# A change to a kernel

A Trainium2 kernel in Tile. Each change is traced through the code before it is run; then its result is given, and at the end why.

## The inputs

From the reference program:

~~~python
D_MODEL = 1024
BATCH = 1
SEQ = 1024
DEPTH = 1
GRID_W = 64
CTX_LEN = 256
D_MIX = D_MODEL
HEAD_DIM = 64
RW_W = D_MIX // 4
RW_H = RW_W // HEAD_DIM
RW_DH = HEAD_DIM
RW_LW = 64
RW_LA = 64
RW_LG = 128
NA_W = D_MIX // 2
NA_H = NA_W // HEAD_DIM
NA_KR = 8
NA_KC = 16
SC_W = D_MIX - RW_W - NA_W
SC_K = 3
PEER_H = 8
PEER_NKEYS = 128
PEER_N = PEER_NKEYS * PEER_NKEYS
PEER_DQ = 256
PEER_TOPK = 16
PEER_CHUNK = 128
NORM_EPS = 1e-6
GN_EPS = 64e-5
NEG_INF = -1e30
IN_SPLITS = (RW_W, RW_W, RW_W, 2 * RW_LW, 2 * RW_LA, RW_LG, NA_W, NA_W, NA_W, SC_W, SC_W, SC_W)
D_IN = sum(IN_SPLITS)
kernel_name = 'hybrid_rwkv7_natten_shortconv_peer_dit'
_drawn_inputs = setup_inputs
def setup_inputs(seed: int = 0) -> dict:
    key = jax.random.key(seed)
    keys = iter(jax.random.split(key, 32))
    nrm = lambda shape, std: std * jax.random.normal(next(keys), shape, jnp.float32)
    L, D = DEPTH, D_MODEL
    return {
        'x': nrm((BATCH, SEQ, D), 1.0),
        'c': nrm((BATCH, D), 1.0),
        'ctx': nrm((BATCH, CTX_LEN, D), 1.0),
        'c_ctx': nrm((D,), 1.0),
        'ada_w': nrm((L, D, 6 * D), 0.5 * D ** -0.5),
        'ada_b': nrm((L, 6 * D), 0.02),
        'norm1_g': 1.0 + nrm((L, D), 0.02),
        'norm2_g': 1.0 + nrm((L, D), 0.02),
        'w_in': nrm((L, D, D_IN), D ** -0.5),
        'rw_w0': jnp.linspace(-5.0, 1.0, RW_W, dtype=jnp.float32) + nrm((L, 2, RW_W), 0.1),
        'rw_w_up': nrm((L, 2, RW_LW, RW_W), 0.5 * RW_LW ** -0.5),
        'rw_a0': nrm((L, 2, RW_W), 0.1),
        'rw_a_up': nrm((L, 2, RW_LA, RW_W), 0.5 * RW_LA ** -0.5),
        'rw_g_up': nrm((L, RW_LG, RW_W), RW_LG ** -0.5),
        'rw_k_k': 0.85 + nrm((L, RW_W), 0.05),
        'rw_k_a': 1.0 + nrm((L, RW_W), 0.05),
        'rw_r_k': nrm((L, RW_H, RW_DH), 0.1),
        'rw_lnx_g': 1.0 + nrm((L, RW_W), 0.02),
        'na_rpb': nrm((L, NA_H, 2 * NA_KR - 1, 2 * NA_KC - 1), 0.1),
        'sc_conv_w': nrm((L, SC_K, SC_W), SC_K ** -0.5),
        'w_out': nrm((L, D_MIX, D), D_MIX ** -0.5),
        'peer_q_w': nrm((L, D, PEER_H * PEER_DQ), D ** -0.5),
        'peer_sub_keys': nrm((L, PEER_H, 2, PEER_NKEYS, PEER_DQ // 2), (PEER_DQ // 2) ** -0.5),
        'peer_u': nrm((L, PEER_N, D), D ** -0.5),
        'peer_v': nrm((L, PEER_N, D), PEER_TOPK ** -0.5),
        'final_g': 1.0 + nrm((D,), 0.02),
    }
def setup_inputs(seed=0):
    import zlib
    import numpy as np
    out = dict(_drawn_inputs(seed))
    spreads = {}
    factors = {'ctx': 2.719,
     'ada_b': 2.822,
     'norm1_g': 6.633,
     'norm2_g': 64.0,
     'rw_w_up': 64.0,
     'rw_a0': 64.0,
     'rw_a_up': 14.946,
     'rw_k_k': 64.0,
     'rw_k_a': 64.0,
     'rw_lnx_g': 64.0,
     'na_rpb': 64.0,
     'final_g': 7.633,
     'c_ctx': 3.387,
     'rw_w0': 8.0,
     'peer_q_w': 3.221,
     'peer_sub_keys': 3.247,
     'peer_u': 3.934,
     'peer_v': 3.206}
    for name, (base, spread) in spreads.items():
        noise = np.random.default_rng([zlib.crc32(name.encode()), seed]).standard_normal(out[name].shape)
        drawn = base * np.exp(spread * noise) if base else spread * noise
        out[name] = jnp.asarray(drawn.astype(out[name].dtype))
    for name, factor in factors.items():
        out[name] = (out[name] * factor).astype(out[name].dtype)
    return out
~~~

## The kernel

This version passes the check below. Parts that the changes do not touch are left out, as marked.

~~~python
import itertools
from contextlib import ExitStack
import numpy as np
import concourse.bass as bass
import concourse.tile as tile
from concourse import mybir
from concourse._compat import with_exitstack
F32 = mybir.dt.float32
F32R = mybir.dt.float32r
BF16 = mybir.dt.bfloat16
I32 = mybir.dt.int32
U32 = mybir.dt.uint32
AF = mybir.ActivationFunctionType
OP = mybir.AluOpType
AX = mybir.AxisListType
P = 128
D = 1024
KD = D // P
TC = 256
TL = 1024
T = TC + TL
TBLK = ((0, 256), (256, 512), (768, 512))
LBLK = ((256, 512), (768, 512))
NCH = T // 64
E05 = float(np.exp(np.float32(-0.5)))
(C_ID, C_ONE, C_BD) = range(3)
(C_S0, C_I0, C_S1, C_I1, C_L16, C_L32, C_STK, C_M16, C_X0, C_X1) = range(10)
NCST = 13
GTILES = (0, 6, 7)
DTILES = (1, 2, 3, 4, 5)
GT, NG = len(GTILES), len(GTILES) * P
TD = len(DTILES) * P
GROUPS = ((0, 256), (256, 512), (768, 256))
DBLK = ((0, 256), (256, 384))
EB, VB = 4, 7
PACE = dict(b1=(80, 60), g1=(30, 60), u=460)
@with_exitstack
def hybrid_kernel(ctx: ExitStack, tc: tile.TileContext, A: dict, out: bass.AP, dbg=None):
    nc = tc.nc
    dbg = dbg or {}
    def tap(name, ap):
        if name in dbg:
            nc.sync.dma_start(dbg[name], ap)
    def pool(name, bufs=1, side="left"):
        return tc.tile_pool(name=name, bufs=bufs, side=side, reuse_waits="tile")
    def ppool(name):
        return tc.tile_pool(name=name, bufs=1, space=bass.MemoryType.PSUM, reuse_waits="tile")
    const = ctx.enter_context(pool("const"))
    dram = ctx.enter_context(tc.tile_pool(name="dram", bufs=1, space=bass.MemoryType.DRAM))
    def cload(name, shape, src):
        t = const.tile(shape, F32, tag=name, name=name)
        nc.sync.dma_start(t, src)
        return t
    d_k = dram.tile([P, 2, T], F32, name="d_k")
    d_kk = dram.tile([P, 2, T], F32, name="d_kk")
    d_r = dram.tile([P, 2, TL], F32, name="d_r")
    d_lw = dram.tile([P, T], F32, name="d_lw")
    d_la = dram.tile([P, T], F32, name="d_la")
    d_gt = dram.tile([P, 2, TL], F32, name="d_gt")
    d_v = dram.tile([T, 256], F32, name="d_v")
    d_q = dram.tile([P, 4, TL], F32, name="d_q")
    d_kn = dram.tile([P, 4, T], F32, name="d_kn")
    d_vn = dram.tile([T, 512], F32, name="d_vn")
    d_y = dram.tile([P, KD, TL], F32, name="d_y")
    d_ys = dram.tile([P, 2, 16, 64], F32, name="d_ys")
    d_x1 = dram.tile([TL, D], F32, name="d_x1")
    d_h2 = dram.tile([NG, D], F32, name="d_h2")
    d_ht = dram.tile([P, KD, P], F32, name="d_ht")
    d_u = dram.tile([P, 2, TL], F32, name="d_u")
    d_zb = dram.tile([P, 2, TL], F32, name="d_zb")
    d_h = dram.tile([P, KD, T], F32, name="d_h")
    d_ge = dram.tile([P * P, TD], F32, name="d_ge")
    d_g = dram.tile([P * P, TD], F32, name="d_g")
    st_w = ExitStack()
    W = [st_w.enter_context(pool("wst", 2, "right"))]
    WT = [W[0], ("w", "wh", "wl"), 2]
    st_n = ExitStack()
    sq = st_n.enter_context(pool("sq", 2, "right"))
    cc = cload("cc", [P, KD, 2], A["cc"])
    crl = W[0].tile([P, D], F32, name="crl", bufs=1)
    crc = sq.tile([P, D], F32, name="crc", bufs=1)
    nc.sync.dma_start(crl, A["c_rows"][:, 0, :])
    nc.sync.dma_start(crc, A["c_rows"][:, 1, :])
    cst2 = cload("cst2", [P, 3, P], A["cst"][:, 0:3, :])
    ident, ones, onbd = cst2[:, 0, :], cst2[:, 1, :], cst2[:, 2, :]
    ab = cload("ab", [P, 48], A["ada_b"])
    n1g = cload("n1g", [P, KD], A["norm1_g"])
    xts = []
    for t0, n in TBLK:
        xts.append(sq.tile([P, KD, n], F32, name=f"xt{t0}", bufs=1))
    nc.sync.dma_start(xts[0], A["xT"][:, :, 0:TC])
    modT = const.tile([P, 48, 2], F32, name="modT")
    epst = {}
    def eps_tile(v):
        if v not in epst:
            epst[v] = const.tile([P, 1], F32, name=f"eps{len(epst)}")
            nc.vector.memset(epst[v], v)
        return epst[v]
    for v_ in (1e-6, 1e-12, 64e-5):
        eps_tile(v_)
    def rsqrt(pl, dst, ms, n, eps, scale, tag, get=None):
        get = get or (lambda nm: pl.tile([P, n], F32, tag=nm, name=nm, bufs=1))
        y, t = get(tag + "y")[:, :n], get(tag + "t")[:, :n]
        nc.scalar.activation(y, ms, AF.Ln, bias=eps_tile(eps), scale=scale)
        nc.scalar.activation(y, y, AF.Exp, scale=-0.5)
        nc.scalar.activation(t, y, AF.Square)
        nc.vector.scalar_tensor_tensor(t, ms, eps / scale, t, op0=OP.add, op1=OP.mult)
        nc.vector.scalar_tensor_tensor(t, t, -0.5 * scale, y, op0=OP.mult, op1=OP.mult)
        nc.vector.scalar_tensor_tensor(dst, y, 1.5, t, op0=OP.mult, op1=OP.add)
    def mm3(ps, lt, rt, start, stop):
        (lh_, ll_), (rh_, rl_) = lt, rt
        nc.tensor.matmul(ps, lh_, rh_, start=start, stop=False)
        nc.tensor.matmul(ps, lh_, rl_, start=False, stop=False)
        nc.tensor.matmul(ps, ll_, rh_, start=False, stop=stop)
    scc = const.tile([P, KD, 2], F32, name="scc")
    nc.scalar.activation(scc, cc, AF.Tanh, scale=0.5)
    nc.vector.tensor_scalar(scc, scc, 0.5, 0.5, op0=OP.mult, op1=OP.add)
    nc.vector.tensor_mul(scc, scc, cc)
    st_p = ExitStack()
    pw1 = st_p.enter_context(ppool("pw1"))
    NBANK = {"ra": 3, "rb": 2, "ch": 1, "pj": 2}
    def drain(gen):
        for _ in gen:
            pass
    def bank(name, tag):
        return pw1.tile([P, 512], F32, tag=tag, name=name, bufs=NBANK[tag])
    HB = {}
    NWB = 2
    def new_h(blk, i):
        for nm in ("hbh", "hbl"):
            HB[nm] = [W[0].tile([P, 512], F32R, tag=f"{nm}{k}", name=f"{nm}{k}_{blk[0]}{i}", bufs=1) for k in range(KD)]
    def split_h(k, x_, n):
        h1 = HB["hbh"][k][:, :n]
        nc.scalar.copy(h1, x_)
        nc.gpsimd.tensor_tensor(HB["hbl"][k][:, :n], x_, h1.bitcast(F32), op=OP.subtract)
    def load_h(t0, n, i):
        new_h((t0, n), i)
        for k2 in range(KD // 2):
            hf = WT[0].tile([P, 2, 512], F32, tag=WT[1][0], name=f"hf{k2}_{t0}{i}", bufs=NWB)[:, :, :n]
            nc.sync.dma_start(hf, d_h[:, 2 * k2:2 * k2 + 2, t0:t0 + n])
            for j in range(2):
                split_h(2 * k2 + j, hf[:, j, :], n)
    def load_w(m):
        w = WT[0].tile([P, KD, P], F32, tag=WT[1][0], name=f"w{m}", bufs=NWB)
        nc.sync.dma_start(w, A["w_in"][:, m])
        return w
    def split_w(w, name):
        wh = WT[0].tile([P, KD, P], F32R, tag=WT[1][1], name=f"wh{name}", bufs=WT[2])
        nc.scalar.copy(wh, w)
        wl = WT[0].tile([P, KD, P], F32R, tag=WT[1][2], name=f"wl{name}", bufs=WT[2])
        nc.vector.tensor_tensor(wl, w, wh.bitcast(F32), op=OP.subtract)
        return wh, wl
    def sumsq(b):
        n = TBLK[b][1]
        ps = bank(f"ss{b}", "pj")[:, :n]
        for k in range(KD):
            x2 = sq.tile([P, 512], F32, tag="x2", name=f"x2_{b}{k}", bufs=3)[:, :n]
            nc.scalar.activation(x2, xts[b][:, k, :], AF.Square)
            nc.tensor.matmul(ps, ones, x2, start=k == 0, stop=k == KD - 1)
        return ps
    def silu_rows(c_, t):
        nc.scalar.activation(t, c_, AF.Tanh, scale=0.5)
        nc.vector.tensor_scalar(t, t, 0.5, 0.5, op0=OP.mult, op1=OP.add)
        nc.vector.tensor_mul(c_, c_, t)
        return c_
    def ada_rows(pl, m, scbs, bufs):
        w = pl.tile([P, 2, D], F32, tag="awT", name=f"awT{m}", bufs=bufs)
        i = m if m < 8 else m - 8
        nc.sync.dma_start(w, A["ada_wT"][i:i + 2].rearrange("a p d -> p a d"))
        for a in range(2):
            for j, scb in enumerate(scbs):
                o_ = pl.tile([P, D], F32, tag="awo", name=f"awo{m}{a}{j}", bufs=2) if j + 1 < len(scbs) else w[:, a, :]
                nc.vector.tensor_tensor_reduce(o_, w[:, a, :], scb, 1.0, 0.0, OP.mult, OP.add, modT[:, m + a, j:j + 1])
    ss = [sumsq(0)]
    scbs = [silu_rows(c_, sq.tile([P, D], F32, tag="awo", name=f"ct{j}", bufs=2)) for j, c_ in enumerate((crl, crc))]
    for m in range(8, 16, 2):
        w = sq.tile([P, 2, KD, P], F32, tag="aw", name=f"aw{m}", bufs=4)
# ... lines 178 to 187 left out
    sc1 = const.tile([P, KD, 2], F32, name="sc1")
    nc.vector.scalar_tensor_tensor(sc1, modT[:, 8:16, :], 1.0,
                                   n1g.unsqueeze(2).to_broadcast([P, KD, 2]), op0=OP.add, op1=OP.mult)
    def normed(b):
        (t0, n), j, x_ = TBLK[b], int(b == 0), xts[b]
        r_ = sq.tile([P, n], F32, name=f"rst{b}", bufs=1)
        rsqrt(sq, r_, ss[b], n, 1e-6, 1.0 / D, f"rn{n}")
        for k in range(KD):
            nc.vector.tensor_mul(x_[:, k, :], x_[:, k, :], r_)
            nc.scalar.activation(x_[:, k, :], x_[:, k, :], AF.Identity, bias=modT[:, k, j:j + 1], scale=sc1[:, k, j:j + 1])
            if b == 0:
                split_h(k, x_[:, k, :], n)
        nc.sync.dma_start(d_h[:, :, t0:t0 + n], x_)
# ... lines 201 to 219 left out
    def proj(m, blk, evac):
        wh, wl = split_w(wpre.pop(0) if wpre else load_w(m), m)
        t0, n = blk
        ps = bank(f"pj{m}_{t0}", "pj")
        for k in range(KD):
            mm3(ps[:, :n], (wh[:, k, :], wl[:, k, :]), (HB["hbh"][k][:, :n], HB["hbl"][k][:, :n]), k == 0, k == KD - 1)
        return evac(ps[:, :n], t0, n)
    def stg(name):
        return W[0].tile([P, 512], F32, tag="stg", name=name, bufs=4)
    def spill(dst, off=0, func=None, scale=1.0):
        def f(ps, t0, n):
            s = stg(f"sg{t0}")[:, :n]
            if func is None and scale == 1.0:
                ev = nc.scalar.copy(s, ps)
            else:
                ev = nc.scalar.activation(s, ps, func or AF.Copy, scale=scale)
            nc.scalar.dma_start(dst[:, t0 - off:t0 - off + n], s)
            return ev
        return f
    def spill_tok(dst, c0):
        def f(ps, t0, n):
            s = stg(f"st{t0}")[:, :n]
            nc.scalar.copy(s, ps)
            pt = bank(f"ptk{c0}{t0}", "pj")
            for j in range(n // P):
                nc.tensor.transpose(pt[:, j * P:(j + 1) * P], s[:, j * P:(j + 1) * P], ident)
            s2 = stg(f"st2{t0}")[:, :n]
            ev = nc.scalar.copy(s2, pt[:, :n])
            nc.scalar.dma_start(dst[t0:t0 + n, c0:c0 + P].rearrange("(j p) c -> p j c", p=P),
                                s2.rearrange("p (j c) -> p j c", c=P))
            return ev
        return f
    def kev(h):
        def f(ps, t0, n):
            s = stg(f"ks{h}{t0}")[:, :n]
            nc.scalar.copy(s, ps)
            nc.scalar.dma_start(d_k[:, h, t0:t0 + n], s)
            s2 = stg(f"k2{h}{t0}")[:, :n]
            nc.scalar.activation(s2, s, AF.Square, scale=kkt[:, h:h + 1])
            pn = bank(f"kn{h}{t0}", "pj")
            nc.tensor.matmul(pn[:, :n], onbd, s2, start=True, stop=True)
            rs = stg(f"kr{h}{t0}")[:, :n]
            rsqrt(W[0], rs, pn[:, :n], n, 1e-12, 1.0, f"kn{n}", stg)
            nc.vector.scalar_tensor_tensor(rs, s, kkt[:, h:h + 1], rs, op0=OP.mult, op1=OP.mult)
            nc.sync.dma_start(d_kk[:, h, t0:t0 + n], rs)
        return f
    def gev(ps, t0, n):
        s = stg(f"sg{t0}")
        nc.scalar.activation(s, ps, AF.Tanh, scale=0.5)
        nc.vector.tensor_scalar(s, s, 0.5, 0.5, op0=OP.mult, op1=OP.add)
        for h in range(2):
            pg = bank(f"pg{h}{t0}", "pj")
            nc.tensor.matmul(pg, gup[:, h * P:(h + 1) * P], s, start=True, stop=True)
            s2 = stg(f"gt{h}{t0}")
            nc.scalar.copy(s2, pg)
            nc.scalar.dma_start(d_gt[:, h, t0 - TC:t0 - TC + n], s2)
    def rwkv_inputs(blk):
        proj(6, blk, spill(d_lw, func=AF.Tanh))
        proj(7, blk, spill(d_la))
        for h in range(2):
            proj(2 + h, blk, kev(h))
            proj(4 + h, blk, spill_tok(d_v, h * P))
        if blk[0]:
            for h in range(2):
                proj(h, blk, spill(d_r[:, h, :], TC))
            proj(8, blk, gev)
    def more_ada(n):
        for m in itertools.islice(left, n):
            w = WT[0].tile([P, D], F32, tag=WT[1][0], name=f"awT{m}", bufs=NWB)
            nc.sync.dma_start(w, A["ada_wT"][m - 8])
            nc.vector.tensor_tensor_reduce(w, w, crl, 1.0, 0.0, OP.mult, OP.add, modT[:, m, 0:1])
    def conv_inputs(blk):
        for i in range(2):
            zc = stg(f"zc{i}{blk[0]}")
            yield proj(23 + i, blk, lambda ps, t0, n, zc=zc: nc.scalar.copy(zc, ps))
            def uev(ps, t0, n, i=i, zc=zc):
                ev = nc.vector.tensor_mul(zc, ps, zc)
                nc.sync.dma_start(d_u[:, i, t0 - TC:t0 - TC + n], zc)
                return ev
            yield proj(25 + i, blk, uev)
            yield proj(21 + i, blk, spill(d_zb[:, i, :], TC))
    def head_inputs(blk, na=0):
        for i in range(4):
            more_ada(na)
            yield proj(13 + i, blk, spill(d_kn[:, i, :]))
            yield proj(17 + i, blk, spill_tok(d_vn, i * P))
            if blk[0]:
                more_ada(na)
                yield proj(9 + i, blk, spill(d_q[:, i, :], TC, scale=0.125))
    rwkv_inputs(TBLK[0])
    st_c = ExitStack()
    cw = st_c.enter_context(pool("cw"))
    cst = cw.tile([P, NCST - 3, P], F32, name="cst")
    nc.sync.dma_start(cst, A["cst"][:, 3:, :])
    zt = cw.tile([P, P], F32, name="zt")
    nc.vector.memset(zt, 0.0)
    wup = cw.tile([P, 4, P], F32, name="wup")
    aup = cw.tile([P, 4, P], F32, name="aup")
    nc.sync.dma_start(wup, A["rw_w_up"])
    nc.sync.dma_start(aup, A["rw_a_up"])
    hb = cw.tile([P, 8], F32, name="hb")
    nc.vector.tensor_scalar_mul(hb[:, 0:4], w0t, 0.5)
    nc.vector.tensor_scalar_mul(hb[:, 4:8], a0t, 0.5)
    d1 = cw.tile([P, 4, 65], F32, name="d1")
# ... lines 324 to 334 left out
    RN = {}
    def rot(name, shape, n):
        if name not in RN:
            ts = [cw.tile(shape, F32, name=f"{name}{i}") for i in range(n)]
            for t in ts:
                nc.vector.memset(t, 0.0)
            RN[name] = [ts, 0]
        r = RN[name]
        r[1] += 1
        return r[0][(r[1] - 1) % n]
    def bdv(t):
        return t.rearrange("p c (a b) -> p c a b", a=2)
    def v4(ap):
        return ap.rearrange("p (c t) -> p c t", t=64)
    def b2(ap):
        return ap.unsqueeze(2).to_broadcast([P, 4, 2, 64])
    dgz = d_g.rearrange("(p a) t -> p (a t)", p=P)
    zfill = []
    SYNC = mybir.DependencyInfo(mybir.DependencyClass.Sync, mybir.DependencyReason.DATA)
    def batch(step, d):
        g = 0 if step == 0 else (step if d == 0 else 5 - step)
        c0, t0, lat = 4 * g, 256 * g, g > 0
        last = g in seen
        if lat:
            seen.add(g)
        if last:
            bo = gp.tile([P, 2, 4], F32, tag="bo", name=f"bo{g}", bufs=2)
            tl = t0 - TC
        S = [None, None]
        Y = gp.tile([P, 8, 16], F32, tag="Y", name=f"Y_{step}{d}", bufs=2)
        E16 = gp.tile([P, 8, 16], F32, tag="E16", name=f"E16_{step}{d}", bufs=2)
        lwt = gp.tile([P, 2, 256], F32, tag="lwt", name=f"lwt{step}{d}", bufs=1)
        nc.sync.dma_start(lwt[:, 0, :], d_lw[:, t0:t0 + 256])
        nc.sync.dma_start(lwt[:, 1, :], d_la[:, t0:t0 + 256])
        for h in range(2):
            ci = 2 * d + h
            def gt(name, shape, bufs=1, h=h):
                return gp.tile(shape, F32, tag=name, name=f"{name}_{step}{d}{h}", bufs=bufs)
# ... lines 373 to 398 left out
            for _ in range(2 if step else 0):
                zs = P * TD // 32
                zi = len(zfill) * zs
                zf = nc.scalar.dma_start(dgz[:, zi:zi + zs].rearrange("p (a b) -> p a b", b=P),
                                       zt.unsqueeze(1).to_broadcast([P, zs // P, P]))
                tc.add_manual_dep(zf.ins, first.ins.name, SYNC, reason="one at a time")
# ... lines 405 to 422 left out
            pe, pi = gt("pe", [P, 4, 65]), gt("pi", [P, 4, 65])
            sl = slice(None, None, 1 if d == 0 else -1)
            fl = lambda t_: t_.rearrange("p c t -> p (c t)")[:, sl]
            nc.vector.tensor_tensor_scan(fl(pe), fl(de), d1, 0.0, OP.mult, OP.add)
            nc.vector.tensor_tensor_scan(fl(pi), fl(di), d1, 0.0, OP.mult, OP.add)
            inc, exc, inv = pe[:, :, 1 - d:65 - d], pe[:, :, d:64 + d], pi[:, :, 1 - d:65 - d]
            tot = pe[:, :, 64:65] if d == 0 else pe[:, :, 0:1]
            nb, kd = v4(gt("x2", [P, 256])), v4(gt("x4", [P, 256]))
            nc.vector.scalar_tensor_tensor(nb, kk, -1.0, at, op0=OP.mult, op1=OP.mult)
# ... lines 432 to 448 left out
            p1, p2 = bank(f"p1_{step}{ci}", "ra"), bank(f"p2_{step}{ci}", "ra")
            o_ = 0 if lat else 64
            for lhs, pp_ in ((bb, p1), (kb, p2)):
                for u in range(4):
# ... lines 453 to 456 left out
            def m4(i):
                return cst[:, i, :].rearrange("p (a b) -> p a b", a=2).unsqueeze(1).to_broadcast([P, 4, 2, 64])
            mS, mI = m4(C_S0 if d == 0 else C_S1), m4(C_I0 if d == 0 else C_I1)
            E, lk = gt("E", [P, 4, P], 3), gt("lk", [P, 4, P])
            bn, gk = gt("bn", [P, 4, 256], 4), gt("gk", [P, 4, P], 4)
            def msk(dst, src, m):
                nc.vector.tensor_mul(bdv(dst), src.unsqueeze(2).to_broadcast([P, 4, 2, 64]), m)
            ex = v4(gt("q", [P, 256]))
            nc.vector.tensor_mul(ex, p1v[:, :, 1, :], cst[:, C_X0 if d == 0 else C_X1, 0:64].unsqueeze(1).to_broadcast([P, 4, 64]))
            nc.vector.tensor_reduce(E16[:, 4 * h:4 * h + 4, :], ex.rearrange("p u (b c) -> p u c b", c=16), op=OP.add, axis=AX.X)
            msk(E, p1v[:, :, 1, :], mS)
# ... lines 468 to 481 left out
            nc.scalar.copy(rx[:, :, P:], ps[:, :256].rearrange("p (c b) -> p c b", c=4))
            S[h] = dict(E=E, bn=bn, gk=gk, kt=kt, rx=rx, krd=krd, vS=vS, gt=gt)
        nc.vector.tensor_copy(Y, id16.unsqueeze(1).to_broadcast([P, 8, 16]))
        yb = gp.tile([P, 8, 16], F32, tag="yb", name=f"yb_{step}{d}", bufs=1)
        for r in (range(15, 0, -1) if d == 0 else range(0, 15)):
            nc.vector.stream_shuffle(yb.rearrange("p a b -> p (a b)"), Y.rearrange("p a b -> p (a b)"),
                                     [16 * (i // 16) + r for i in range(32)])
            nc.vector.tensor_mul(yb, yb, E16[:, :, r:r + 1].to_broadcast([P, 8, 16]))
            nc.vector.tensor_add(Y, Y, yb)
        for h in range(2):
            s, ci = S[h], 2 * d + h
            gt = s["gt"]
            XT = gt("XT", [P, 4, P], 2)
# ... lines 495 to 500 left out
            X = gt("X", [P, 4, P], 2)
# ... lines 502 to 531 left out
        for h in range(2):
            s, ci = S[h], 2 * d + h
            pr = rot("pr", [P, 4, 256], 2)
            na_ = 2 if lat else 1
            for u2 in range(2):
                ps = bank(f"pr_{step}{ci}{u2}", "rb")
# ... lines 538 to 547 left out
            s["pr"] = pr
        ych = bank(f"yc_{step}{d}", "ch") if lat else None
        mch = bank(f"mc_{step}{d}", "rb")
        for i in range(4):
            for h in range(2):
                s, ci = S[h], 2 * d + h
                u = i if d == 0 else 3 - i
                v_, x2_ = s["vS"][:, u, :], s["x12"][:, u, P:]
                M = Mst.get(ci)
                if step < 4 or i < 3:
                    pm = mch[:, h * 256 + u * 64:h * 256 + u * 64 + 64]
                    nc.tensor.matmul(pm, s["kt"][:, u, :], v_, start=True, stop=False)
                    nc.tensor.matmul(pm, s["bn"][:, u, 0:P], x2_, start=False, stop=M is None)
                    if M is not None:
                        nc.tensor.matmul(pm, s["pr"][:, u, 0:P], M, start=False, stop=True)
                    Mn = gp.tile([P, 64], F32, tag=f"M{ci}", name=f"M_{step}{ci}{i}", bufs=2)
                    nc.scalar.copy(Mn, pm)
                    Mst[ci] = Mn
                if lat:
# ... lines 567 to 569 left out
                    nc.tensor.matmul(py, s["pr"][:, u, P:], M, start=False, stop=True)
        if not lat:
            return
        y = gp.tile([P, 2, 4, 64], F32, tag="y", name=f"y{step}{d}", bufs=1)
        src = ych.rearrange("p (h c b) -> p h c b", h=2, c=4)
        if not last:
            nc.scalar.copy(y, src)
            nc.scalar.dma_start(d_ys[:, :, c0 - 4:c0, :], y)
            return
        gs = gp.tile([P, 2, 256], F32, tag="gs", name=f"gs{g}", bufs=1)
# ... lines 580 to 584 left out
        st_ = gp.tile([P, 4, 8], F32, tag="st", name=f"st{g}", bufs=1)
# ... lines 586 to 590 left out
        y2 = gp.tile([P, 4, P], F32, tag="pm", name=f"ysq{g}", bufs=1).rearrange("p c (a b) -> p (c a) b", a=2)
# ... lines 592 to 630 left out
    with pool("cv", 1, "right") as cvp:
        for i in range(2):
            u, zb = cvp.tile([P, TL + 2], F32, tag="cu", name=f"cu{i}"), cvp.tile([P, TL], F32, tag="cz", name=f"cz{i}")
# ... lines 634 to 637 left out
            s_ = cvp.tile([P, TL], F32, tag="cs", name=f"cs{i}")
# ... lines 639 to 643 left out
    def attend(na, qbs, w0, w1, tags, nbuf):
        q0, nq, nk = qbs[0] * P, len(qbs) * P, TC + w1 - w0
        yns = [na.tile([P, 512], F32, tag=f"yn{i}", name=f"yn{qb}", bufs=1) for i, qb in enumerate(qbs)]
        ns = TC + (640 if any(4 <= 2 * qb <= 10 for qb in qbs) else 512)
        for hd in range(8):
            f, half = divmod(hd, 2)
            if not half:
                vN, fs = na.tile([P, nk // P, P], F32, tag="vN", name=f"vN{f}{q0}", bufs=2), slice(f * P, (f + 1) * P)
# ... lines 652 to 654 left out
            kd = na.tile([P, nk], F32, tag="kd", name=f"kd{hd}{q0}", bufs=1)
            kh = na.tile([P, nk], F32R, tag="kh", name=f"kh{hd}{q0}", bufs=nbuf[3])
            qd = na.tile([P, nq], F32, tag="qd", name=f"qd{hd}{q0}", bufs=nbuf[3])
            qs = na.tile([P, nq], F32R, tag="qs", name=f"qs{hd}{q0}", bufs=nbuf[3])
# ... lines 659 to 664 left out
            kl = na.tile([P, nk], F32R, tag="kl", name=f"kl{hd}{q0}", bufs=nbuf[3])
# ... lines 666 to 669 left out
            for i, qb in enumerate(qbs):
                r = 2 * qb
                inner = 4 <= r <= 10
                k0, nw = ((r - 4) * 64, 640) if inner else ((0, 512) if r < 4 else (512, 512))
                if inner:
                    if bin_ is None:
                        bin_ = na.tile([P, 640], F32, tag="bin", name=f"bin{hd}{qb}", bufs=nbuf[2])
                        nc.sync.dma_start(bin_, A["rpbm"][hd].rearrange("p a b -> p (a b)"))
                    bi = bin_
                else:
                    bi = na.tile([P, 512], F32, tag="bi", name=f"bi{hd}{qb}", bufs=2)
# ... lines 681 to 683 left out
                s = na.tile([P, ns], F32, tag="s", name=f"s{hd}{qb}", bufs=nbuf[0])
                m2 = na.tile([P, 8], F32, tag="m2", name=f"m2{hd}{qb}", bufs=3)
# ... lines 686 to 703 left out
                pT = na.tile([P, ns // P, P], F32, tag="pT", name=f"pT{hd}{qb}", bufs=nbuf[1])
                for j0 in range(0, nb_, 4):
                    jn = min(4, nb_ - j0)
                    ps = bank(f"pt{hd}{qb}{j0}", tags[1])
                    for j in range(jn):
                        nc.tensor.transpose(ps[:, j * P:(j + 1) * P], s[:, (j0 + j) * P:(j0 + j + 1) * P], ident)
                    dst = pT[:, j0:j0 + jn, :].rearrange("p a b -> p (a b)")
                    if j0 == 0:
                        nc.scalar.copy(dst, ps[:, :jn * P])
                    else:
                        nc.vector.tensor_copy(dst, ps[:, :jn * P])
                po = bank(f"po{hd}{qb}", tags[2])
                for j in range(nb_):
                    vt_ = j if j < 2 else j + (k0 - w0) // P
                    nc.tensor.matmul(po[:, :64], pT[:, j, :], vN[:, vt_, half * 64:(half + 1) * 64], start=j == 0, stop=j == nb_ - 1)
                yield nc.vector.tensor_scalar_mul(yns[i][:, hd * 64:(hd + 1) * 64], po[:, :64], m2[:, 7:8])
            if half:
                for i0 in range(0, len(qbs), 4):
                    n_ = min(4, len(qbs) - i0)
                    ps = bank(f"yt{f}{q0}{i0}", tags[1])
                    for i in range(n_):
                        nc.tensor.transpose(ps[:, i * P:(i + 1) * P], yns[i0 + i][:, f * P:(f + 1) * P], ident)
                    yt = na.tile([P, 4 * P], F32, tag="yt", name=f"yt{f}{q0}{i0}", bufs=1)[:, :n_ * P]
                    nc.scalar.copy(yt, ps[:, :n_ * P])
                    nc.scalar.dma_start(d_y[:, 2 + f, q0 + i0 * P:q0 + (i0 + n_) * P], yt)
    NEG = -3.0e38
# ... lines 730 to 735 left out
    idx = ip.tile([P, 8, P], I32, name="idx")
    gate = ip.tile([P, 8, P], F32, name="gate")
    sc2 = ip.tile([P, KD], F32, name="sc2")
    nc.vector.scalar_tensor_tensor(sc2, modT[:, 32:40, 0], 1.0, n2g, op0=OP.add, op1=OP.mult)
    tcol = ip.tile([P, 8], F32, name="tcol")
    nc.gpsimd.iota(tcol, pattern=[[P, 8]], base=0, channel_multiplier=1, allow_small_or_imprecise_dtypes=True)
    iota = ip.tile([P, 16], BF16, name="iota")
# ... lines 743 to 745 left out
    def paced(ins):
        if pace[0] is not None:
            tc.add_manual_dep(ins.ins, pace[0].ins.name, SYNC, reason="in step with the products")
        return ins
    def group(gi, tp_, eng):
        f0, n = GROUPS[gi]
        nt = n // P
        x1 = tp_.tile([P, KD, n], F32, tag="x1", name=f"x1_{gi}")
# ... lines 754 to 756 left out
        else:
            ah = tp_.tile([P, KD, n], F32R, tag="ah", name=f"ah{gi}")
            al = tp_.tile([P, KD, n], F32R, tag="al", name=f"al{gi}")
        for k in (2, 3, 4, 6, 7, 0, 1, 5):
            yk = tp_.tile([P, n], F32, tag="yk", name=f"yk{gi}{k}", bufs=3)
# ... lines 762 to 764 left out
        for m in range(KD):
            wh, wl = split(du, A["w_out"][:, m], [P, KD, P], "u", f"wo{gi}{m}", 3, eng)
            ps = bank(f"o{gi}{m}", "rb")[:, :n]
            for i, k in enumerate((2, 3, 4, 6, 7, 0, 1, 5)):
                mm3(ps, (wh[:, k, :], wl[:, k, :]), (ah[:, k, :], al[:, k, :]), i == 0, i == KD - 1)
            yield nc.vector.scalar_tensor_tensor(x1[:, m, :], ps, modT[:, 16 + m, 0:1], x1[:, m, :], op0=OP.mult, op1=OP.add)
        def to_rows(dst, t0, nt):
            for tt in range(nt):
                for q in range(2):
                    ps = bank(f"xt{gi}{tt}{q}", "ra")
                    for j in range(4):
                        nc.tensor.transpose(ps[:, j * P:(j + 1) * P], x1[:, q * 4 + j, tt * P:(tt + 1) * P], ident)
                    xr = tp_.tile([P, 512], F32, tag="xr", name=f"xr{gi}{tt}{q}", bufs=2)
                    nc.scalar.copy(xr, ps)
                    nc.scalar.dma_start(dst[t0 + tt * P:t0 + (tt + 1) * P, q * 512:(q + 1) * 512], xr)
        pq = bank(f"s2{gi}", "ra")[:, :n]
        for k in range(KD):
            x2 = tp_.tile([P, n], F32, tag="yk", name=f"x2n{gi}{k}", bufs=3)
# ... lines 783 to 785 left out
        r2 = tp_.tile([P, n], F32, tag="r2", name=f"r2{gi}")
        rsqrt(tp_, r2, pq, n, 1e-6, 1.0 / D, "rn2", lambda nm: tp_.tile([P, n], F32, tag=f"yk", name=f"{nm}{gi}", bufs=3))
        if gi != 1:
            ah = tp_.tile([P, KD, n], F32R, tag="ah", name=f"hh{gi}")
            al = tp_.tile([P, KD, n], F32R, tag="al", name=f"hl{gi}")
# ... lines 791 to 800 left out
        for hp2 in range(16):
# ... lines 802 to 805 left out
            keys = tp_.tile([P, P], F32, tag="keys", name=f"keys{gi}{hp2}", bufs=2)
            nc.sync.dma_start(keys, A["keysT"][hp2])
            qh = tp_.tile([P, n], F32, tag="qh", name=f"qh{gi}{hp2}", bufs=2)
# ... lines 809 to 812 left out
            so = tp_.tile([P, n], F32, tag="so", name=f"so{gi}{hp2}", bufs=3)
            ev = nc.scalar.copy(so, ps[:, :n])
            for tt in range(nt):
                top_keys(f0 // P + tt, hp2, so[:, tt * P:(tt + 1) * P])
            yield ev
    tops = {}
    def top_keys(tt, hp2, s_):
        if hp2 == 0:
            tops[tt] = (tk.tile([P, 16, 16], F32, tag="tv", name=f"tv{tt}", bufs=6), tk.tile([P, 16, 16], U32, tag="ti", name=f"ti{tt}", bufs=6))
        tv, ti = tops[tt]
        nc.vector.max(tv[:, hp2, 0:8], s_)
        nc.vector.max_index(ti[:, hp2, 0:8], tv[:, hp2, 0:8], s_)
        nc.vector.match_replace(s_, tv[:, hp2, 0:8], s_, NEG)
        nc.vector.max(tv[:, hp2, 8:16], s_)
        nc.vector.max_index(ti[:, hp2, 8:16], tv[:, hp2, 8:16], s_)
    def topk(tt):
        tv, ti = tops[tt]
        tf = tk.tile([P, 8, 2, 16], BF16, tag="tf", name=f"tf{tt}")
# ... lines 831 to 833 left out
        cand = tk.tile([P, 8, 50], F32, tag="cand", name=f"cand{tt}")
        cpos = 0
        for i0, i1 in ((0, 1), (1, 2), (2, 3), (3, 4), (4, 5), (5, 8), (8, 16)):
            ni, nj = i1 - i0, 16 // (i0 + 1) if i0 < 8 else 1
            dst = cand[:, :, cpos:cpos + ni * nj].rearrange("p h (i j) -> p h i j", j=nj)
            nc.vector.tensor_add(dst, a_[:, :, i0:i1].unsqueeze(3).to_broadcast([P, 8, ni, nj]),
                                 b_[:, :, 0:nj].unsqueeze(2).to_broadcast([P, 8, ni, nj]))
            cpos += ni * nj
        ts_ = tk.tile([P, 8, 16], F32, tag="ts", name=f"ts{tt}")
        tpx = tk.tile([P, 8, 16], U32, tag="tpx", name=f"tpx{tt}")
        for h in range(8):
# ... lines 845 to 849 left out
            nc.vector.max_index(tpx[:, h, 8:16], ts_[:, h, 8:16], s_)
            yield
        pf = tk.tile([P, P], BF16, tag="pf", name=f"pf{tt}")
        nc.scalar.copy(pf, tpx.rearrange("p a b -> p (a b)"))
        pb = tk.tile([P, 2, P], BF16, tag="pb", name=f"pb{tt}")
# ... lines 855 to 858 left out
        for s0, w_ in zip(starts[1:], widths[1:]):
            e_ = tk.tile([P, P], BF16, tag="e_", name=f"e{tt}{s0}", bufs=2)
            nc.vector.tensor_scalar(e_, pf, float(s0), None, op0=OP.is_ge)
            nc.vector.scalar_tensor_tensor(pb[:, 1, :], e_, -float(w_), pb[:, 1, :], op0=OP.mult, op1=OP.add)
            nc.vector.tensor_add(pb[:, 0, :], pb[:, 0, :], e_)
        yield
        ij = tk.tile([P, 2, 8, 16], F32, tag="ij", name=f"ij{tt}")
        for s in range(2):
            eq = tk.tile([P, P, 16], BF16, tag="eq", name=f"eq{tt}{s}")
# ... lines 868 to 871 left out
            nc.vector.tensor_reduce(ij[:, s], e4, op=OP.add, axis=AX.X)
            yield
        i_, j_ = (ij[:, s].rearrange("p a b -> p (a b)") for s in range(2))
        if tt in GTILES:
            nc.vector.scalar_tensor_tensor(idx[:, tt, :], i_, 128.0, j_, op0=OP.mult, op1=OP.add)
        else:
            nc.vector.scalar_tensor_tensor(i_, i_, 128.0, j_, op0=OP.mult, op1=OP.add)
            nc.vector.tensor_scalar(idx[:, tt, :], i_, float(TD), tcol[:, DTILES.index(tt):DTILES.index(tt) + 1], op0=OP.mult, op1=OP.add)
# ... lines 880 to 882 left out
        gs = tk.tile([P, 8], F32, tag="gs", name=f"gs{tt}")
# ... lines 884 to 888 left out
    def scatter(tt):
        prev, mine = zfill, []
        for h in range(8):
            cur = []
            for s in range(16 * h, 16 * h + 16):
# ... lines 894 to 899 left out
                for c in prev:
                    tc.add_manual_dep(st.ins, c.ins.name, SYNC, reason="sums of the heads in turn")
                cur.append(st)
                yield
            prev = cur
            mine += cur
        scats.extend(mine)
        last_scat.extend(prev)
    def split(pl, src, shape, tag, name, bufs, eng):
        w = pl.tile(shape, F32, tag=tag, name=name, bufs=2)
        nc.sync.dma_start(w, src)
        wh = pl.tile(shape, F32R, tag=tag + "h", name=name + "h", bufs=bufs)
        nc.scalar.copy(wh, w)
        wl = pl.tile(shape, F32R, tag=tag + "l", name=name + "l", bufs=bufs)
        eng.tensor_tensor(wl, w, wh.bitcast(F32), op=OP.subtract)
        return wh, wl
# ... lines 916 to 920 left out
    WT[:] = du, ("u", "uh", "ul"), 3
    with pool("tp") as tp_:
        drain(group(0, tp_, nc.gpsimd))
    g2b = ex.tile([P, D], F32, name="g2b")
    for q in range(2):
        ps = bank(f"g2{q}", "pj")
        for j in range(4):
            k = q * 4 + j
            dg = ex.tile([P, P], F32, tag="dg", name=f"dgx{k}")
            nc.vector.tensor_scalar_mul(dg, ident, modT[:, 40 + k, 0:1])
            nc.tensor.matmul(ps[:, j * P:(j + 1) * P], ones, dg, start=True, stop=True)
        nc.scalar.copy(g2b[:, q * 512:(q + 1) * 512], ps)
    UVB, AHEAD = 7, 4
    def finish(tt, *parts):
        x1r, fg, acc = (ex.tile([P, D], F32, tag="uv", name=f"{n_}{tt}", bufs=UVB) for n_ in ("x1r", "fg", "fin"))
        nc.sync.dma_start(x1r, d_x1[tt * P:(tt + 1) * P, :])
        nc.sync.dma_start(fg, A["final_g"])
        for q, part in enumerate(parts):
            d_ = slice(q * 512, (q + 1) * 512)
            nc.vector.tensor_mul(acc[:, d_], part, g2b[:, d_])
        nc.vector.tensor_add(acc, acc, x1r)
        sm = ex.tile([P, 2], F32, tag="sm", name=f"sm{tt}", bufs=2)
        nc.scalar.activation(x1r, acc, AF.Square, accum_out=sm[:, 0:1])
        rsqrt(ex, sm[:, 1:2], sm[:, 0:1], 1, 1e-6, 1.0 / D, "fn")
        nc.vector.scalar_tensor_tensor(acc, acc, sm[:, 1:2], fg, op0=OP.mult, op1=OP.mult)
        nc.sync.dma_start(out[tt * P:(tt + 1) * P, :], acc)
    def rows(tab, tt, use):
        q = []
        for s in range(P):
            r = ex.tile([P, D], F32, tag="uv", name=f"r{tab[5:]}{tt}_{s}", bufs=UVB)
            paced(nc.gpsimd.indirect_dma_start(out=r, out_offset=None, in_=A[tab],
                                               in_offset=bass.IndirectOffsetOnAxis(ap=idx[:, tt, s:s + 1], axis=0)))
            q.append(r)
            if len(q) > AHEAD:
                use(s - AHEAD, q.pop(0))
            yield
        for i in range(AHEAD):
            use(P - AHEAD + i, q.pop(0))
    def gathered():
        for i, tt in enumerate(GTILES):
            while tt not in sorted_:
                next(srt)
            h2 = ex.tile([P, D], F32, tag="h2", name=f"h2_{tt}")
            nc.sync.dma_start(h2, d_h2[i * P:(i + 1) * P, :])
            act = ex.tile([P, P], F32, tag="act", name=f"act{tt}", bufs=2)
            yield from rows("peer_u", tt, lambda s, u: nc.vector.tensor_tensor_reduce(
                u, u, h2, 1.0, 0.0, OP.mult, OP.add, act[:, s:s + 1]))
            w = ex.tile([P, P], F32, tag="gw", name=f"gw{tt}", bufs=2)
            nc.scalar.activation(w, act, AF.Gelu_apprx_tanh)
            nc.vector.tensor_mul(w, w, gate[:, tt, :])
            acc = ex.tile([P, D], F32, tag="acc", name=f"acc{tt}")
            def add(s, v):
                if s == 0:
                    nc.vector.tensor_scalar_mul(acc, v, w[:, 0:1])
                else:
                    nc.vector.scalar_tensor_tensor(acc, v, w[:, s:s + 1], acc, op0=OP.mult, op1=OP.add)
            yield from rows("peer_v", tt, add)
            finish(tt, acc[:, :512], acc[:, 512:])
    gat = gathered()
    done = [0]
    def advance(n):
        while done[0] < n:
            done[0] += 1
            next(gat, None)
    def sorts():
        for tt in range(8):
            yield from topk(tt)
            sorted_.append(tt)
            yield
    def chain():
        for tt in DTILES:
            while tt not in sorted_:
                next(srt)
            yield from scatter(tt)
    sorted_, srt, sca = [], sorts(), chain()
    gbase, sdone = [0], [0]
    def beside(gen, n, ng, ns=0, nsort=0, upto=None):
        g0, s0 = gbase[0], sdone[0]
        for i, ins in enumerate(gen):
            pace[0] = ins
            advance(g0 + (i + 1) * ng // n)
            for _ in range(nsort):
                if upto not in sorted_:
                    next(srt)
            while sdone[0] < s0 + (i + 1) * ns // n:
                sdone[0] += 1
                next(sca, None)
        while upto is not None and upto not in sorted_:
            next(srt)
        gbase[0] = g0 + ng
    while 0 not in sorted_:
        next(srt)
    load_h(*TBLK[2], 2)
    def heads():
        hin = head_inputs(TBLK[2])
        for i in range(4):
            yield next(hin)
        with pool("nb1") as na:
            for i, ev in enumerate(attend(na, range(2, 6), 0, 1024, ("ra", "rb", "ch"), (3, 2, 1, 1))):
                yield ev
                if i % 3 == 2:
                    next(hin, None)
    beside(heads(), 36, *PACE["b1"])
    st_w.close()
    hb2 = st_u.enter_context(pool("hb2"))
    hd_["h2"] = [hb2.tile([P, KD, TD], F32R, name=n_) for n_ in ("h2h", "h2l")]
    h2h, h2l = hd_["h2"]
    with pool("tp1", 1, "right") as tp_:
        ht = du.tile([P, KD, P], F32, tag="u", name="ht", bufs=2)
        nc.sync.dma_start(ht, d_ht)
        nc.scalar.copy(h2h[:, :, :P], ht)
        nc.vector.tensor_tensor(h2l[:, :, :P], ht, h2h[:, :, :P].bitcast(F32), op=OP.subtract)
        beside(group(1, tp_, nc.gpsimd), 24, *PACE["g1"])
    n0, s0 = gbase[0], sdone[0]
    def last_tiles():
        with pool("nb", 2, "right") as na:
            yield from attend(na, range(6, 8), 512, 1024, ("ra", "ra", "rb"), (2, 2, 1, 2))
        with pool("tp2", 1, "right") as tp_:
            yield from group(2, tp_, nc.vector)
    rest = last_tiles()
    for e in range(P):
        while sdone[0] < s0 + (e + 1) * (TD - s0 + 24) // P:
            sdone[0] += 1
            next(sca, None)
        next(rest, None)
        for _ in range(2):
            if e > 44:
                next(srt, None)
        advance(n0 + (e + 1) * PACE["u"] // P)
        uh, ul = split(du, A["peer_ut"][e], [P, KD, P], "u", f"du{e}", 3, nc.vector)
        ge = hb2.tile([P, TD], F32, tag="ge", name=f"ge{e}", bufs=3)
        for t0, n in DBLK:
            ps = bank(f"ds{e}_{t0}", "pj")[:, :n]
            for k in range(KD):
                mm3(ps, (uh[:, k, :], ul[:, k, :]), (h2h[:, k, t0:t0 + n], h2l[:, k, t0:t0 + n]), k == 0, k == KD - 1)
            ev = nc.scalar.activation(ge[:, t0:t0 + n], ps, AF.Gelu_apprx_tanh)
        pace[0] = ev
        nc.scalar.dma_start(d_ge[e * P:(e + 1) * P, :], ge)
    drain(sca)
    drain(srt)
    st_u.close()
    st_k.close()
    dn = st_i.enter_context(pool("dn", 1, "right"))
    NT2 = 2 * TD // P
    stay = [bank(f"dp{i}", t) for i, t in enumerate(("ra", "ra", "ra", "rb", "rb", "pj", "pj"))]
    dacc = dn.tile([P, NT2 - len(stay), 512], F32, name="dacc")
    NGRP = P // EB
    for g in range(NGRP):
        ws, vs = [], []
        for j in range(EB):
            e = g * EB + j
            wt = dn.tile([P, TD], F32, tag="dw", name=f"dw{e}", bufs=2)
            nc.sync.dma_start(wt, d_ge[e * P:(e + 1) * P, :])
            gt_ = dn.tile([P, TD], F32, tag="dg", name=f"dgt{e}", bufs=1)
            ld = nc.sync.dma_start(gt_, d_g[e * P:(e + 1) * P, :])
            for c in last_scat:
                tc.add_manual_dep(ld.ins, c.ins.name, SYNC, reason="all gates in place")
            nc.vector.tensor_mul(wt, wt, gt_)
            wh = dn.tile([P, TD], F32R, tag="dwh", name=f"dwh{e}", bufs=VB)
            nc.scalar.copy(wh, wt)
            wl = dn.tile([P, TD], F32R, tag="dwl", name=f"dwl{e}", bufs=VB)
            nc.vector.tensor_tensor(wl, wt, wh.bitcast(F32), op=OP.subtract)
            ws.append((wh, wl))
            vs.append(split(dn, A["peer_v"][e * P:(e + 1) * P, :], [P, D], "v", f"dv{e}", VB, nc.gpsimd))
        def acc_of(i, ps, first, last):
            tt, q = divmod(i, 2)
            c_, d_ = slice(tt * P, (tt + 1) * P), slice(q * 512, (q + 1) * 512)
            for j in range(EB):
                mm3(ps, (ws[j][0][:, c_], ws[j][1][:, c_]), (vs[j][0][:, d_], vs[j][1][:, d_]), first and j == 0, last and j == EB - 1)
        nr, k = NT2 - len(stay), 0
        for r in range(nr):
            ps = bank(f"dq{g}{r}", "ch")
            acc_of(len(stay) + r, ps, True, True)
            if g == 0:
                pace[0] = nc.scalar.copy(dacc[:, r], ps)
            else:
                pace[0] = nc.vector.tensor_add(dacc[:, r], ps, dacc[:, r])
            for i in range(r * len(stay) // nr, (r + 1) * len(stay) // nr):
                acc_of(i, stay[i], g == 0, g == NGRP - 1)
            n1 = n0 + PACE["u"]
            advance(n1 + (g * nr + r + 1) * (GT * 2 * P - n1) // (NGRP * nr - 4))
    advance(10 ** 6)
    for tt in range(TD // P):
        finish(DTILES[tt], *(stay[i] if i < len(stay) else dacc[:, i - len(stay)] for i in (2 * tt, 2 * tt + 1)))
    st_i.close()
    st_p.close()
    tap("yT", d_y)
def layout(inputs):
    f = {k: np.asarray(v) for k, v in inputs.items()}
    c = np.ascontiguousarray
    o = {}
    fm = lambda a: c(a.reshape(-1, P).T)
    o["xT"] = c(np.concatenate([f["ctx"][0], f["x"][0]], 0).T.reshape(KD, P, T).transpose(1, 0, 2))
    o["c_rows"] = c(np.broadcast_to(np.stack([f["c"][0], f["c_ctx"]]), (P, 2, D)))
    o["cc"] = c(np.stack([fm(f["c"][0]), fm(f["c_ctx"])], -1))
    blk = lambda w: c(w.reshape(KD, P, -1, P).transpose(1, 2, 0, 3))
    w = f["ada_w"][0]
    o["ada_w"] = blk(w[:, D:2 * D])
    o["ada_wT"] = c(np.concatenate([w[:, :D], w[:, 2 * D:]], 1).T.reshape(40, P, D))
    o["ada_b"] = fm(f["ada_b"][0])
    o["norm1_g"], o["norm2_g"] = fm(f["norm1_g"][0]), fm(f["norm2_g"][0])
    w = f["w_in"][0]
    o["w_in"] = blk(w)
    o["rw_w0"] = c(f["rw_w0"][0].reshape(4, P).T)
    o["rw_a0"] = c(f["rw_a0"][0].reshape(4, P).T)
    for n in ("rw_w_up", "rw_a_up"):
        u = np.zeros((2, 64, 2, 2, P), np.float32)
        for d in range(2):
            u[d, :, d] = f[n][0, d].reshape(64, 2, P)
        o[n] = c(u.reshape(P, 4, P))
    o["rw_g_up"] = c(f["rw_g_up"][0])
    o["rw_k_k"], o["rw_k_a"] = fm(f["rw_k_k"][0]), fm(f["rw_k_a"][0])
    o["rw_r_k"] = fm(f["rw_r_k"][0].reshape(-1))
    g = f["rw_lnx_g"][0].reshape(2, 2, 64)
    o["rw_lnx_g"] = c(np.repeat(g.transpose(1, 0, 2), 64, axis=0))
    o["sc_conv_w"] = c(f["sc_conv_w"][0].T.reshape(2, P, 3).transpose(1, 0, 2))
    rpb = f["na_rpb"][0]
    ci = np.arange(64)
    lo = np.clip(ci - 8, 0, 48)
    ok = (ci[None, :] >= lo[:, None]) & (ci[None, :] < lo[:, None] + 16)
    dc = np.clip(ci[None, :] - ci[:, None] + 15, 0, 30)
    t = np.where(ok[None, None], rpb[:, :, dc], np.float32(-1e30)).transpose(0, 2, 1, 3)
    b = np.full((8, P, 16, 64), -1e30, np.float32)
    b[:, :64, 0:15] = t
    b[:, 64:, 1:16] = t
    o["rpb"] = b
    m = np.full((8, P, 10, 64), -1e30, np.float32)
    m[:, :64, 0:8] = t[:, :, 3:11]
    m[:, 64:, 1:9] = t[:, :, 3:11]
    o["rpbm"] = m
    o["w_out"] = blk(f["w_out"][0])
    o["q_w"] = blk(f["peer_q_w"][0])
    o["keysT"] = c(f["peer_sub_keys"][0].reshape(16, P, P).transpose(0, 2, 1))
    o["peer_ut"] = c(f["peer_u"][0].T.reshape(KD, P, P, P).transpose(2, 1, 0, 3))
    o["peer_u"], o["peer_v"] = c(f["peer_u"][0]), c(f["peer_v"][0])
    o["final_g"] = c(np.broadcast_to(f["final_g"], (P, D)))
    i, j = np.arange(P)[:, None], np.arange(P)[None, :]
    same = i // 64 == j // 64
    k = np.zeros((P, NCST, P), np.float32)
    tri = {C_S0: i < j, C_I0: i <= j, C_S1: i > j, C_I1: i >= j}
    k[:, C_ID] = i == j
    k[:, C_BD] = same
    for c_, t_ in tri.items():
        k[:, 3 + c_] = same & t_
# ... lines 1165 to 1174 left out
def kernel(**inputs):
    import concourse.bacc as _bacc
    from concourse.bass_utils import run_bass_kernel_spmd as _run
    nc = _bacc.Bacc("TRN2", target_bir_lowering=False, num_devices=1)
    arrays, args = {}, {}
    for name, a in layout(inputs).items():
        arrays[f"in_{name}_dram"] = a
        args[name] = nc.dram_tensor(f"in_{name}_dram", a.shape, mybir.dt.from_np(a.dtype), kind="ExternalInput").ap()
    o = nc.dram_tensor("out_0_dram", (TL, D), F32, kind="ExternalOutput").ap()
# ... lines 1184 to 1188 left out
~~~

## The check

Each version is built for the chip and then run in the instruction-level simulator with its race detector on. The run must end, and the outputs must be finite and agree with the reference within bounds. A version can fail by a data race, a semaphore race, a deadlock, NaN or inf, wrong values, a read of memory that it has not written, or a refusal by the build. The simulator fills memory that was never written with NaN and refuses most reads of bytes that still belong to an earlier tile. Tile gives a tile its slot at its first write; tiles of one tag take their slots in the order in which the code first writes them, while other ready work may be reordered; a deadlock over slots is found when the kernel is built.

## Change 1, to the kernel above

~~~diff
--- before.py
+++ after.py
@@ -33,7 +33,8 @@
 GROUPS = ((0, 256), (256, 512), (768, 256))
 DBLK = ((0, 256), (256, 384))
 EB, VB = 4, 7
-PACE = dict(b1=(80, 60), g1=(30, 60), u=460)
+PACE = dict(b1=(80, 60), g1=(30, 60), u=360)
+REST = (14, 4)
 @with_exitstack
 def hybrid_kernel(ctx: ExitStack, tc: tile.TileContext, A: dict, out: bass.AP, dbg=None):
     nc = tc.nc
@@ -1035,8 +1036,12 @@
     def last_tiles():
         with pool("nb", 2, "right") as na:
             yield from attend(na, range(6, 8), 512, 1024, ("ra", "ra", "rb"), (2, 2, 1, 2))
+        yield from range(REST[0])
         with pool("tp2", 1, "right") as tp_:
-            yield from group(2, tp_, nc.vector)
+            for i, ev in enumerate(group(2, tp_, nc.vector)):
+                yield ev
+                if i == 7:
+                    yield from range(REST[1])
     rest = last_tiles()
     for e in range(P):
         while sdone[0] < s0 + (e + 1) * (TD - s0 + 24) // P:
@@ -1044,9 +1049,9 @@
             next(sca, None)
         next(rest, None)
         for _ in range(2):
-            if e > 44:
+            if len(sorted_) < (8 if e > 42 + sum(REST) else 6):
                 next(srt, None)
-        advance(n0 + (e + 1) * PACE["u"] // P)
+        advance(min(n0 + (e + 1) * PACE["u"] // P, 2 * P if 6 not in sorted_ else 6 * P))
         uh, ul = split(du, A["peer_ut"][e], [P, KD, P], "u", f"du{e}", 3, nc.vector)
         ge = hb2.tile([P, TD], F32, tag="ge", name=f"ge{e}", bufs=3)
         for t0, n in DBLK:
~~~

### Trace

1. The diff, hunk by hunk.
- Constants: `PACE["u"]` goes from 460 to 360; `REST = (14, 4)` is new.
- `last_tiles`: 14 empty yields after `attend`, 4 more after the yield `i == 7` of `group(2, ...)`. No instruction is added; the trace position of group 2 moves.
- `next(srt, None)` is now gated by `len(sorted_)`: cap 6 up to e = 60, cap 8 after. Touches the `tk` tags `tv`, `ti` (bufs=6), and the `ip` tiles `idx`, `gate`.
- `advance` is capped at 256 until tile 6 is sorted. Touches tags `uv`, `h2`, `acc`, and `d_h2`, `d_x1`, `out`.

2. Yields of `rest`. `attend` yields once per head and query block: 8 × 2 = 16, consumed at e = 0..15. `group` yields 8 times in the `m` loop and 16 times in the `hp2` loop, 24 in all, matching `beside(group(1, ...), 24, ...)`. Part of `group` is left out, so that count rests on the printed yields and this constant.
- Old: group 2 at e = 16..39, generator ends at e = 40.
- New: e = 16 closes pool `nb` and gives the first empty yield; empties run e = 16..29; `m` loop e = 30..37; empties e = 38..41; `hp2` loop e = 42..57; e = 58 closes `tp2`.
The generator ends inside the 128 trips, so `tp2` is closed before `st_u.close()`, in stack order.

3. Are `tops[6]` and `tops[7]` complete before `topk(6)`? `top_keys` for `hp2 = 15` is traced at e = 57. The gate opens when `e > 42 + 18`, at e = 61. Before that the loop calls `next(srt)` only while `len(sorted_) < 6`. `sorts` runs `sorted_.append(tt)` and then `yield`, so the call that appends tile 5 stops before `topk(6)`. The gate holds with three trips to spare.

4. Other callers of `next(srt)`. `chain` calls it only `while tt not in sorted_` for tt in 1..5, so it stops at the append of tile 5. `gathered` calls it for tile 6 when it resumes after tile 0. Tile 0 yields 128 times in `rows("peer_u")` and 128 in `rows("peer_v")`; call 257 runs the trailing `use` calls, `finish(0)` and then `while 6 not in sorted_`. The cap `2 * P` = 256 stops exactly one call short.
With n0 = 80 + 30 = 110 the uncapped target is 110 + (e+1)·360//128: 112 at e = 0, 256 at e = 51 (146 + 110), 259 at e = 52. From e = 52 the cap is what blocks call 257, and it stays until tile 6 is in `sorted_`.

5. Earlier sorting of tiles 1..5. The old loop's own `next(srt, None)` began at e = 45; the new one calls `srt` from e = 0. `tops[0..1]` come from group 0 and `tops[2..5]` from group 1 (f0 = 256, n = 512), both traced to their last `top_keys` before the loop: `drain` (group 0) and `beside` (group 1) each iterate their generator to the end. Every `tv`/`ti` read has a traced writer. `idx` and `gate` are written per `[:, tt, :]`, and `scatter(tt)` starts only once tt is in `sorted_`.

6. Slots of `tv` and `ti`, bufs=6, eight tiles. Tiles 0..5 take six allocations; `tv6` and `tv7` are first written at e = 42 and need two freed slots. `topk` shows 8 + 1 + 2 = 11 yields plus the one in `sorts`, about 12 calls a tile (lines of `topk` are left out). At two calls a trip, tiles 1..5 take at most about 30 trips, so all six earlier tiles have their last readers traced before e = 42. No slot wait points forward in the trace.

7. When tiles 6 and 7 are sorted. Two calls a trip from e = 61: tile 6 is appended near e = 66, tile 7 near e = 72. At e = 66 the target is 110 + 188 = 298, a jump of 42 calls: `finish(0)`, the load `nc.sync.dma_start(h2, d_h2[i * P:(i + 1) * P, :])` for i = 1, and the first gathers. The writes of `d_h2` and `d_x1` are in left-out lines of `group`; group 2 is wholly traced by e = 58, so any such write precedes this read and Tile orders the pair.

8. End of the loop. At e = 127 the target is min(470, 768) = 470, equal to `n1 = n0 + PACE["u"]`. The next phase spreads 768 − 470 = 298 calls over `NGRP * nr - 4` = 92 of 96 steps, and `advance(10 ** 6)` takes the rest. Tile 7 starts at call 513, after `drain(srt)`, which runs `sorts` to its end, so `next(srt)` in `gathered` is not reached on an exhausted generator. `finish(6)` moves into the dense phase, after `st_u.close()` and `st_k.close()`; it uses pool `ex`, which the final `finish(DTILES[tt], ...)` calls use later still, so `ex` is open.

9. The scatter count. `sdone` reaches s0 + (640 − s0 + 24) = 664 at e = 127, then `drain(sca)`. `last_scat` is complete before the loads of `d_g` take their manual dependencies.

10. Can `paced` close a cycle? Each gather depends on `pace[0]`, an instruction already traced: the Gelu of the previous e, or the `dacc` copy or add. Edges run from later to earlier trace positions. The `uv` tag holds at most 5 queued rows (`AHEAD` = 4, plus the new one) and `finish` takes 3 after the queue is emptied, within `UVB` = 7. During the stall at e = 52..65 four `uv` tiles and `acc` stay live; group 2 draws on none of these tags.

11. Tags shared between group 2 and the e loop. Both use `split(du, ..., "u", ..., 3, ...)`. In each trip `next(rest)` completes an `m` step, whose `wh`, `wl` readers are traced before its yield, ahead of that trip's `du{e}` split. PSUM: the loop uses `pj`; group 2 shows `rb` and `ra`. `pq` opens and is read by `rsqrt` within one `next`, now at e = 42. `x1`, `ah`, `al` stay live through the four empty trips in `tp2`, which nothing else allocates from. The bank tag of the `hp2` step is left out; its `ps` is evacuated by `ev` before the yield. No accumulation group straddles a yield.

12. Space. No tile or buffer count is added. `nb` still closes at e = 16; `tp2` opens at e = 30 beside the same open pools (`hb2`, `du`, `ex`, `tk` among them). The peak is unchanged in composition.

13. Weighing. The change reorders tracing only, and every moved read has its writer traced earlier. The riskiest new access is the read of `tops[6]` in `topk(6)`: `top_keys` ends at e = 57, `len(sorted_) < (8 if e > 42 + sum(REST) else 6)` holds it to e = 61, and `2 * P if 6 not in sorted_` keeps `gathered` from forcing it at e = 52. What remains is a slot cycle or a miscounted yield in left-out lines, possible but not shown. The version should pass.

Verdict before the run: it passes the check (chance of passing: 88 in 100).

### Result

The version passed the check.

## Why change 1 passed

A near version read memory that it had not written, or went out of bounds:

~~~text
RuntimeError: Attempt to read data for sbuf tensor ti6_19622 (id: 2639) accessed memory that's potentially conflicting with
  - ti0_8881 (line 822, id: 1429)
~~~

From that version to this one:

~~~diff
--- before.py
+++ after.py
@@ -1052,5 +1052,5 @@
             if len(sorted_) < (8 if e > 42 + sum(REST) else 6):
                 next(srt, None)
-        advance(n0 + (e + 1) * PACE["u"] // P)
+        advance(min(n0 + (e + 1) * PACE["u"] // P, 2 * P if 6 not in sorted_ else 6 * P))
         uh, ul = split(du, A["peer_ut"][e], [P, KD, P], "u", f"du{e}", 3, nc.vector)
         ge = hb2.tile([P, TD], F32, tag="ge", name=f"ge{e}", bufs=3)
~~~

The exposed place is `topk(6)`, which reads `tops[6]`. `top_keys` fills `ti[:, hp2, ...]` one slice a trip, and `REST` moves the `hp2` loop of group 2 to e = 42..57. The deciding rule comes from the code and the message: generators fix trace order, so a read traced before its writer meets bytes that were never written or, in a reused slot as here, bytes that still belong to the slot's earlier tile.

Two paths reach `topk(6)`. The loop's gate, `8 if e > 42 + sum(REST) else 6`, opens at e = 61. `gathered` runs `while tt not in sorted_: next(srt)` at call 257, and `2 * P if 6 not in sorted_` stops `advance` at 256.

The near version lacks that cap. Its target 110 + (e + 1) * 360 // 128 is 256 at e = 51 and 259 at e = 52. There only `hp2` = 0..10 are traced, so `topk(6)` reads slices 11..15 unwritten. `ti` has `bufs=6`, so the seventh tile reuses a freed slot: the message names `ti6_19622` against `ti0_8881`. It names no instruction; the reader is likely the fill of `tf`, in left-out lines.

The original kernel also had no cap, but with u=460 call 257 fell at e = 40, one trip after the last `top_keys` at e = 39. Chip behaviour: not run.

The trace in hindsight. Step 4 decided it: call 257 forces `topk(6)`, the uncapped target passes 256 at e = 52, and the cap blocks it. Step 3 closed the loop's own path. Two details of steps 10 and 11 are off. Step 10 leaves out e = 0, where `pace[0]` is still the last copy yielded by group 1, also already traced. Step 11 calls `ah` and `al` live through the empty trips, though their last printed readers are the matmuls of m = 7 at e = 37.

Steps 2, 6, 7 and 11 rested partly on left-out lines: the yield counts of `group` and `topk`, the writers of `d_h2` and `d_x1`, and the bank tag and buffers of the `hp2` step. The result settles the two doubts of step 13 for the build and the simulator: no slot cycle, and no miscounted yield that matters. The near run fits step 6, with `ti6` on the slot of `ti0`.

To carry over. When a change delays a producer generator or re-paces a consumer, list every caller that can advance the consumer, loops such as `while tt not in sorted_: next(srt)` included. Count the trip at which each first fires against the trip of the producer's last write.
